# A change to a kernel

A Trainium2 kernel in raw Bass. Each change is traced through the code before it is run; then its result is given, and at the end why.

## The inputs

From the reference program:

~~~python
D_MODEL = 1024
BATCH = 1
SEQ = 1024
DEPTH = 1
HEAD_DIM = 64
D_ATTN = D_MODEL // 2
N_HEADS = D_ATTN // HEAD_DIM
DILATED_GROUPS = ((128, 1), (512, 4), (2048, 16))
N_GROUPS = len(DILATED_GROUPS)
N_QKV = 3 * N_GROUPS * N_HEADS * HEAD_DIM
D_HYENA = D_MODEL // 2
HYENA_ORDER = 2
FILTER_EMB = 33
FILTER_WIDTH = 64
DECAY_TARGET = 1e-2
FAST_DECAY_PCT = 0.3
SLOW_DECAY_PCT = 1.5
N_IN = N_QKV + D_ATTN + 3 * D_HYENA + D_HYENA + 2 * D_MODEL
DEEPNORM_ALPHA = (2 * DEPTH) ** 0.25
DEEPNORM_BETA = (8 * DEPTH) ** -0.25
LN_EPS = 1e-5
D_MIX = D_MODEL
SSM_WIDTH = D_MIX // 2
SSM_GROUP = 16
SSM_GROUPS = SSM_WIDTH // SSM_GROUP
SSM_STATE = 64
MLA_HEADS = 4
QK_NOPE = 128
QK_ROPE = 64
QK_DIM = QK_NOPE + QK_ROPE
V_HEAD = 128
MLA_WIDTH = MLA_HEADS * V_HEAD
Q_LORA = 256
KV_LORA = 128
PLE_DIM = 256
ROPE_THETA = 10000.0
Q_BLOCK = 128
RMS_EPS = 1e-6
DT_MIN = 1e-3
DT_MAX = 1e-1
MAX_POS_OFFSET = 4096
DEEPNORM_ALPHA_2 = (2 * DEPTH) ** 0.25
D_IN = sum(IN_SPLITS)
def setup_inputs(seed=0):
    out = dict(first_inputs(seed))
    for name, value in second_inputs(seed + 1).items():
        if name != "x":
            out[name + "_2"] = value
    return out
def setup_inputs(seed=0):
    import zlib
    import numpy as np
    out = dict(_drawn_inputs(seed))
    spreads = {}
    factors = {'b_ada': 4.304,
     'b_in': 5.459,
     'conv_b': 4.704,
     'filt_bias': 3.695,
     'b_out': 8.0,
     'ln_b': 5.656,
     'ln_emb_b_2': 2.901,
     'a_re_2': 64.0,
     'a_im_2': 64.0,
     'log_dt_2': 64.0,
     'b_re_2': 64.0,
     'b_im_2': 64.0,
     'c_re_2': 64.0,
     'c_im_2': 64.0,
     'w_glu_2': 7.655,
     'b_glu_2': 64.0,
     'q_norm_g_2': 8.0,
     'kv_norm_g_2': 8.0,
     'ln_b_2': 2.841}
    for name, (base, spread) in spreads.items():
        noise = np.random.default_rng([zlib.crc32(name.encode()), seed]).standard_normal(out[name].shape)
        drawn = base * np.exp(spread * noise) if base else spread * noise
        out[name] = __import__('jax').numpy.asarray(drawn.astype(out[name].dtype))
    for name, factor in factors.items():
        out[name] = (out[name] * factor).astype(out[name].dtype)
    return out
~~~

## The kernel

This version passes the check below. Parts that the changes do not touch are left out, as marked.

~~~python
import math
from contextlib import ExitStack
from dataclasses import dataclass
from typing import Callable
import numpy as np
import concourse.bass as bass
from concourse import mybir
fp32 = mybir.dt.float32
fp32r = mybir.dt.float32r
i32 = mybir.dt.int32
ALU = mybir.AluOpType
ACT = mybir.ActivationFunctionType
AX = mybir.AxisListType
P = 128
# ... lines 15 to 17 left out
KT = D // P
NT = S // P
HD = 64
CH = 512
N_QKV = 4608
COL_GATTN = N_QKV
COL_HY = COL_GATTN + CH
COL_R = COL_HY + 4 * CH
# ... lines 26 to 52 left out
def shape_constants():
# ... lines 54 to 63 left out
    out["deltas"] = np.abs(np.linspace(math.log(1e-2) / 1.5, math.log(1e-2) / 0.3, CH, dtype=f32))
# ... lines 65 to 94 left out
        self.PS = self.ctx.enter_context(nc.psum_tensor("banks", [P, 8, 512], fp32))
# ... lines 96 to 104 left out
    def at(self, off, *dims):
        assert off + int(np.prod(dims)) <= ARENA, (off, dims)
        return self.shaped(self.A[:, off:off + int(np.prod(dims))], dims)
# ... lines 108 to 174 left out
def front(K):
    nc, io, PS = K.nc, K.io, K.PS
    flat = lambda banks: banks.rearrange("p a b -> p (a b)")
    tile = lambda slot, i, n=1: K.at(SLOT[slot] + CH * i, n * CH)
    def two(a, b):
        (sa, i), (sb, j) = a, b
        first, step = SLOT[sa] + CH * i, SLOT[sb] + CH * j - SLOT[sa] - CH * i
        assert step >= CH and first + 2 * step <= ARENA
        return K.A[:, first:first + 2 * step].rearrange("p (t c) -> p t c", t=2)[:, :, 0:CH]
    both = lambda slot, i: K.at(SLOT[slot] + CH * i, 2, CH)
# ... lines 185 to 191 left out
    late = K.at(SLOT[5] + 4 * CH, 2, 2, CH)
    gate_row, gate_bias, cond = K.at(SLOT[5] + 7 * CH, 256), K.at(SLOT[5] + 6 * CH, 256), K.at(SLOT[5] + 6 * CH + 256, KT, 32)
    o = HT_HI
    mod = K.at(o, CH); o += CH
    w4_first, bias_first = K.at(SLOT[5], CH), K.at(SLOT[5] + CH, CH)
# ... lines 197 to 202 left out
    w4_late, delta, bias_late, tcol = K.at(o, CH), K.at(o + CH, CH), K.at(o + 2 * CH, CH), K.at(o + 3 * CH, 16)
    w4, bias_rows, h3 = [w4_late, w4_first], [bias_late, bias_first], gate
    z_rows, x1_rows = K.at(SLOT[6], NT, CH), K.at(SLOT[5], NT, CH)
# ... lines 206 to 209 left out
    K.h_parts = [(K.part(f"h{c}_hi", HT_HI + 2 * S * c, 2, S), K.part(f"h{c}_rest", HT + 2 * S * c, 2, S)) for c in range(KT // 2)]
# ... lines 211 to 213 left out
    spilled = nc.dram_tensor("filter_spectra", (2, P, 8 * CH), fp32, kind="Internal").ap()
# ... lines 215 to 220 left out
    def spectrum(order, l):
        if order == 0:
            return K.at(SLOT[1] + 2 * CH * l, 2, CH)
        return K.at(SLOT[2] + 2 * CH * l if l < 4 else SLOT[5] + 2 * CH * (l - 4), 2, CH)
# ... lines 225 to 228 left out
    def inverse_tiles(l):
        slot, i = ((4, 4), (4, 6), (4, 0), (4, 2), (3, 0), (3, 2), (3, 4), (3, 6))[l]
        return K.at(SLOT[slot] + CH * i, 2, CH)
# ... lines 232 to 236 left out
    with ExitStack() as ctx:
# ... lines 238 to 255 left out
        def _(sp):
# ... lines 257 to 286 left out
            def load_filter(a):
                for d in range(2):
                    c0 = a * 1024 + d * CH
                    sp.dma_start(w4[a][HD * d:HD * d + HD, :], io["filt_w4"][0, :, c0:c0 + CH]).then_inc(filt_in, 16)
# ... lines 291 to 313 left out
            sp.dma_start(K.at(SLOT[2], 8 * CH), spilled[0]).then_inc(h1_in, 16)
# ... lines 315 to 317 left out
            sp.dma_start(K.at(SLOT[5], 8 * CH), spilled[1]).then_inc(h1_in, 16)
# ... lines 319 to 333 left out
        def _(pool):
# ... lines 335 to 352 left out
            for n in range(2):
                pool.wait_ge(hs_ready, 4 * (n + 1))
                pool.dma_start(spilled[n], K.at(SLOT[1 + n], 8 * CH)).then_inc(spill_out, 16)
# ... lines 356 to 358 left out
        def _(pe):
# ... lines 360 to 397 left out
            def modulation(pair):
                for i in (2 * pair, 2 * pair + 1):
                    pe.wait_ge(wada_in[i], 16)
                if pair:
                    pe.wait_ge(mod_taken, pair)
                for k in range(KT):
                    for q in range(4):
                        last = nc.tensor.matmul(PS[32 * q:32 * q + 32, 2, 0:256], cond[:, k, :], wada[2 * pair + q // 2][:, k, q % 2 * 256:q % 2 * 256 + 256],
# ... lines 406 to 532 left out
        def _(act):
# ... lines 534 to 548 left out
            def modulation_rows(pair):
                act.wait_ge(mod_done, pair + 1)
                dst = mod[:, pair * 256:(pair + 1) * 256] if pair < 2 else gate_row
                nc.scalar.copy(dst, PS[:, 2, 0:256]).then_inc(mod_taken, 1)
# ... lines 553 to 558 left out
            def take_columns(n):
                act.wait_ge(tr_done, n + 1)
                nc.scalar.copy(hT[:, n % 8, n // 8 * 512:(n // 8 + 1) * 512], PS[:, 4 + n % 3, :]).then_inc(xt_taken, 1)
# ... lines 562 to 568 left out
            def round_h(n):
                h, c = n // 4, n % 4
                half = slice(h * 512, (h + 1) * 512)
# ... lines 572 to 575 left out
                nc.scalar.copy(K.h_parts[c][0][:, :, half], hT[:, 2 * c:2 * c + 2, half]).then_inc(h_hi, 1)
            def take_spectrum(stage, l):
# ... lines 578 to 582 left out
                nc.scalar.copy(K.at(SLOT[1] + 2 * CH * l, 2 * CH), flat(PS[:, 4 + 2 * (l % 2):6 + 2 * (l % 2), :])).then_inc(hs_ready, 1)
            def round_weights(T):
                act.wait_ge(w_in[T % 2], 16 * (T // 2 + 1))
                nc.scalar.copy(w_parts[T % 2][0], w_slots[:, T % 2, :]).then_inc(w_hi, 1)
            def take_rows(T):
# ... lines 588 to 591 left out
                for h in range(2):
                    last = nc.scalar.copy(dst[:, 4 * h:4 * h + 4, c * P:(c + 1) * P], PS[:, 2 * (T % 2) + h, :].rearrange("p (i c) -> p i c", c=P))
                last.then_inc(row_ready, 1)
            def take_projection(T):
# ... lines 596 to 608 left out
                for h in range(2):
                    act.wait_ge(proj_mm, 2 * T + h + 1)
                    half = slice(h * 512, (h + 1) * 512)
                    src = PS[:, 2 * (T % 2) + h, :]
                    if T < GHY:
                        dst = ub if T < X2 else x2[:, T - X2, :]
                        last = nc.scalar.activation(dst[:, half], src, ACT.Identity, bias=hyc[:, T:T + 1], scale=cols1[:, 84 + T:85 + T])
                    elif T < 16:
                        last = nc.scalar.activation(ghy[T - GHY][:, half], src, ACT.Silu, bias=bias)
                    else:
                        t, dst = T - 16, pair_dest[T - 16][:, half]
# ... lines 620 to 625 left out
            def take_inverse(a, l):
# ... lines 627 to 630 left out
                if a == 0:
                    nc.scalar.copy(dst, src).then_inc(iv_ready, 1)
                else:
                    for c in range(2):
                        last = nc.scalar.copy(dst.rearrange("p a (c b) -> p c a b", b=P)[:, 2 * c:2 * c + 2],
# ... lines 636 to 642 left out
            for n, name in enumerate(("filt_b1", "filt_b2", "filt_b3", "filt_freq")):
# ... lines 644 to 703 left out
        def _(dve):
# ... lines 705 to 834 left out
            def rest_of_h(n):
                h, c = n // 4, n % 4
                hi, lo = K.h_parts[c]
                half = slice(h * 512, (h + 1) * 512)
                dve.wait_ge(h_hi, n + 1)
                nc.vector.tensor_tensor(lo[:, :, half], hT[:, 2 * c:2 * c + 2, half], hi[:, :, half].bitcast(fp32), ALU.subtract).then_inc(h_rest, 1)
# ... lines 841 to 865 left out
            b_hy, taps = cols1[:, COL_HY // P:COL_HY // P + 12], [cols1[:, 72 + 12 * j:84 + 12 * j] for j in range(3)]
            axpy(edge[:, :, 0], taps[0], -1.0, b_hy, ALU.mult)
            axpy(edge[:, :, 1], taps[2], -1.0, b_hy, ALU.mult)
            link(nc.vector.tensor_tensor(hyc, taps[1], b_hy, ALU.mult))
# ... lines 870 to 944 left out
            for c in range(4):
                blocks = lambda v: v.rearrange("p (a b) -> p a b", b=P)
                yc = K.at(SLOT[6], 8, CH)[:, :, c * P:(c + 1) * P]
# ... lines 948 to 969 left out
VECS = 1408 + 64
STEPS = VECS + 7 * D
def dilated_attention(K):
    nc, io, PS = K.nc, K.io, K.PS
# ... lines 974 to 1044 left out
    with ExitStack() as ctx:
# ... lines 1046 to 1058 left out
        def _(sp):
# ... lines 1060 to 1086 left out
            for n, v in enumerate((io["b_out"][0], io["ln_g"][0], io["ln_b"][0], io["ln_emb_g_2"], io["ln_emb_b_2"])):
# ... lines 1088 to 1120 left out
        def _(pe):
# ... lines 1122 to 1134 left out
            def value_rows(j, n):
# ... lines 1136 to 1139 left out
                for i, v in enumerate(V_JOBS[n]):
# ... lines 1141 to 1143 left out
            def scores(j, u):
# ... lines 1145 to 1151 left out
                for g in ((1, 2) if strided else (0,)):
                    for h, head in enumerate(heads):
# ... lines 1154 to 1170 left out
            def values(j, u):
# ... lines 1172 to 1179 left out
                for b, v in enumerate(blocks):
# ... lines 1181 to 1241 left out
        def _(act):
            def round_weights(T):
                act.wait_ge(w_in[T % 2], 16 * ((T - TILES - 1) // 2 + 1))
                nc.scalar.copy(w_parts[T % 2][0], w_slots[:, T % 2, :]).then_inc(w_hi, 1)
            def round_branch_weights(m):
# ... lines 1247 to 1249 left out
                nc.scalar.copy(wy_parts[m % 2][0], wy_slots[:, m % 2, :]).then_inc(w_hi, 1)
# ... lines 1251 to 1276 left out
            def take_output(j, q):
                act.wait_ge(pv_done, UNITS * j + 4 * q + 4)
                nc.scalar.copy(oT[:, 1 - q // 2, q % 2 * 512:(q % 2 + 1) * 512], PS[:, 4 + q % 2, :]).then_inc(o_ready, 1)
            round_weights(TILES + 1)
            act.wait_ge(K.yhy_out, 16)
            for j in range(pairs):
# ... lines 1283 to 1301 left out
                if j == 0:
                    act.wait_ge(sel_in, 32)
                    nc.scalar.copy(sel[0:36, :, :], sel_raw[0:36, :, :]).then_inc(sel_ready, 1)
                    act.wait_ge(sel_ready, 1)
                nc.scalar.copy(wrow[0:36, :], flat(PS[0:36, 4:6, :])).then_inc(wrow_hi, 1)
                for n in more[18:20]:
                    take_projection(n)
            def round_branch(raw, parts, c):
                nc.scalar.copy(parts[c][0], raw[c]).then_inc(y_hi, 1)
# ... lines 1311 to 1357 left out
        def _(dve):
# ... lines 1359 to 1452 left out
            for m in range(32):
                k, half = m % 16 // 2, slice(m % 2 * 512, (m % 2 + 1) * 512)
# ... lines 1455 to 1458 left out
                out = merged[:, k, half]
# ... lines 1460 to 1462 left out
                else:
                    gate = gates[k][:, half]
# ... lines 1465 to 1484 left out
            self.statistics(row, h)
        self.link(nc.vector.bn_aggr(st[:, 12:14], st[:, 0:12]))
        self.link(nc.vector.tensor_scalar(st[:, 14:15], st[:, 13:14], 1e-5, None, ALU.add), self.var)
        self.dve.wait_ge(self.std, self.var.n)
        self.link(nc.vector.reciprocal(st[:, 15:16], st[:, 15:16]))
        self.link(nc.vector.scalar_tensor_tensor(row, row, st[:, 12:13], gamma, ALU.subtract, ALU.mult))
        self.link(nc.vector.scalar_tensor_tensor(row, row, st[:, 15:16], beta, ALU.mult, ALU.add), *([final] if final else []))
TC = 8
NCH = S // TC
S5M, QTAP, S5S = VECS, VECS + 4096, 10688
S5T, S5W, S5TMP, S5U, S5X, S5G, S5B = 28032, 32128, 36224, 38272, 42368, 46464, 50560
EARLY = 28544
def output_and_states(K):
    nc, io, PS = K.nc, K.io, K.PS
    vec = K.at(VECS, 5, D)
    xin = K.at(VECS + 5 * D, 2, D)
    work = K.at(VECS + 7 * D, 2, D)
    stat = K.at(S5T, 16)
    gate, merged, ident, cols2 = K.at(GATE, D), K.at(MERGED, KT, S), K.at(IDENT, P), K.at(COLS2, 64)
    wout = K.at(WOUT, KT, D)
    x2r, x2T = K.at(X2R, NT, D), K.at(X2T, KT, S)
    x_class = io["x"][0].rearrange("(n r) d -> n r d", r=8)
    xs = K.at(S5X, 32, TC, 16)
    yg = K.at(S5T, TC, CH)
    QR, QN = K.at(QTAP, 16, 9, 16), K.at(QTAP + 2304, 16, 9, 16)
    Tc, Ts = K.at(S5T, 16, NCH), K.at(S5T + 2048, 16, NCH)
# ... lines 1511 to 1517 stand in the diff
    kB, C = K.at(S5B, 2, 16, 16), K.at(S5B + 512, 2, 16, 16)
    pw, rev = K.at(S5B + 1024, 2, 9, 16), K.at(S5B + 1312, 2, 8, 16)
    braw, dskip = K.at(S5B + 1568, 2, 16, 16), K.at(S5B + 2080, CH)
    o = S5S
    ldt = K.at(STEPS, 32)
    names = ("dt", "arg", "magarg", "kk", "mag", "rho", "den", "nr", "kre", "kim", "ta", "tb", "abre", "abim", "arg2")
    v = {}
    for n in names:
        v[n] = K.at(o, 16); o += 16
    args = K.at(o, 4, 16); o += 64
    trig = K.at(o, 4, 16); o += 64
    assert o <= X2T
    are, aim = cols2[:, 0:16], cols2[:, 16:32]
    wlat, lat, squares, ss = K.at(LATW, KT, 448), K.at(LAT, NT, 448), K.at(LATS + 16, 384), K.at(LATS, NT, 2)
    K.x2_rows = nc.dram_tensor("x2_rows", (P, NT * D), fp32, kind="Internal").ap()
    over_c = lambda a: a.unsqueeze(2).to_broadcast([P, 16, 16])
    y_bank = [2, 3, 4, 5, 6, 7, 2, 3]
    with ExitStack() as ctx:
        s = lambda n: K.sem("os_" + n)
        x_in, mm, t_read, x_used, order = [s("x_in0"), s("x_in1")], s("mm"), s("t_read"), s("x_used"), s("order")
        var, std, row_ready, tr, tr_taken = s("var"), s("std"), s("row"), s("tr"), s("tr_taken")
        rows_out, lat_in, lat_mm, lat_ready = s("rows_out"), s("lat_in"), s("lat_mm"), s("lat")
        wxs_in, b_in, c_in, ds_in, aorder = s("wxs_in"), s("b_in"), s("c_in"), s("ds_in"), s("aorder")
        c_tr, c_ready, xs_mm, xs_ready, u_tr, u_ready = s("c_tr"), s("c_ready"), s("xs_mm"), s("xs_ready"), s("u_tr"), s("u_ready")
        dt_ready, arg_ready, trig_ready = s("dt"), s("arg"), s("trig")
        wt_ready, w_tr, w_ready, kb_ready, k_mm, k_ready, m_clear, toeplitz = s("wt"), s("w_tr"), s("w"), s("kb"), s("k_mm"), s("k"), s("m_clear"), s("toeplitz")
# ... lines 1544 to 1547 left out
        def _(pool):
            pool.wait_ge(w_tr, 8)
            nc.gpsimd.memset(K.at(S5M, 4096), 0.0).then_inc(m_clear, 1)
            second.remainders(pool)
        @block.sync
        def _(sp):
            def load_class(r):
                if r >= 2:
                    sp.wait_ge(x_used, r - 1)
                sp.dma_start(xin[:, r % 2, :], x_class[:, r, :]).then_inc(x_in[r % 2], 16)
            def spill(r):
                sp.wait_ge(row_ready, r + 1)
                sp.dma_start(K.x2_rows[:, r * D:(r + 1) * D], x2r[:, r, :]).then_inc(rows_out, 16)
            load_class(0)
            load_class(1)
            for n, name in enumerate(("b_re_2", "b_im_2")):
                sp.dma_start(braw[:, n, :, :], io[name][0].rearrange("(j g) p c -> (g p) j c", g=2)).then_inc(b_in, 16)
            for n, name in enumerate(("c_re_2", "c_im_2")):
                rows = io[name][0].rearrange("(q g) c p -> (g c) q p", q=4)
                for dup in range(2):
                    sp.dma_start(craw[:, n, :, dup * 64:dup * 64 + 64], rows).then_inc(c_in, 16)
            sp.dma_start(dskip, bcast_rows(io["d_skip_2"][0])).then_inc(ds_in, 16)
            for r in range(2, 4):
                load_class(r)
            sp.dma_start(wxs, io["w_in_2"][0, :, 0:CH].rearrange("(k p) n -> p k n", p=P)).then_inc(wxs_in, 16)
            for r in range(4, NT):
                load_class(r)
                spill(r - 4)
            for r in range(4, NT):
                spill(r)
# ... lines 1578 to 1587 stand in the diff
            def out_rows(r):
                if r >= 2:
                    pe.wait_ge(t_read, r - 1)
                for k in range(KT):
                    if r == 0:
                        pe.wait_ge(K.wout_in[k], 16)
                    for h in range(2):
                        last = nc.tensor.matmul(PS[:, 2 * (r % 2) + h, :], merged[:, k, r:S:8], wout[:, k, h * 512:(h + 1) * 512],
                                                start=(k == 0), stop=(k == KT - 1))
                last.then_inc(mm, 1)
            def to_columns(r):
                pe.wait_ge(row_ready, r + 1)
                for g in range(2):
                    n = 2 * r + g
                    if n >= 4:
                        pe.wait_ge(tr_taken, n - 3)
                    for i in range(4):
                        k = 4 * g + i
                        last = nc.tensor.transpose(PS[:, 4 + n % 4, i * P:(i + 1) * P], x2r[:, r, k * P:(k + 1) * P], ident)
                    last.then_inc(tr, 1)
            def inputs(t):
                if t == 0:
                    pe.wait_ge(wxs_in, 16)
                pe.wait_ge(tr_taken, 2 * t + 2)
                if t < 4:
                    pe.wait_ge(t_read, 7 if t < 2 else 8)
                if t >= 6:
                    pe.wait_ge(xs_ready, t - 5)
                for k in range(KT):
                    last = nc.tensor.matmul(PS[:, t % 6, :], x2T[:, k, t:S:TC], wxs[:, k, :], start=(k == 0), stop=(k == KT - 1))
# ... lines 1618 to 1621 left out
                    to_columns(r - 2)
            inputs(0)
            inputs(1)
            to_columns(NT - 2)
            inputs(2)
            to_columns(NT - 1)
            pe.wait_ge(c_in, 64)
            pe.wait_ge(tr_taken, 2 * NT)
            for n in range(2):
                for q in range(4):
                    last = nc.tensor.transpose(PS[:, 6 + n, q * P:(q + 1) * P], craw[:, n, q, :], ident)
            last.then_inc(c_tr, 1)
            for t in range(3, TC):
                inputs(t)
            pe.wait_ge(xs_ready, TC)
            pe.wait_ge(c_ready, 1)
            for n in range(8):
                q, g2 = n // 2, n % 2
                for i in range(4):
                    g = 2 * (4 * q + i) + g2
                    last = nc.tensor.transpose(PS[:, n, i * P:(i + 1) * P], xs[:, g, :, :], ident)
                last.then_inc(u_tr, 1)
            pe.wait_ge(wt_ready, 1)
            for n in range(8):
                pe.wait_ge(u_ready, n + 1)
                q, ri = n // 2, n % 2
                for i in range(4):
# ... lines 1649 to 1665 stand in the diff
                    for g2 in range(2):
                        half = slice(64 * g2, 64 * g2 + 64)
                        last = nc.tensor.matmul(PS[half, n, i * P:(i + 1) * P], W[:, j, ri, half], U[:, g2, j, :], start=True, stop=True)
                last.then_inc(v_mm, 1)
            def latents(i):
                if i >= 2:
                    pe.wait_ge(lat_ready, i - 1)
                for k in range(KT):
                    last = nc.tensor.matmul(PS[:, i % 2, 0:448], x2T[:, k, i * P:(i + 1) * P], wlat[:, k, :], start=(k == 0), stop=(k == KT - 1))
                last.then_inc(lat_mm, 1)
            def outputs(q):
                pe.wait_ge(h_ready, q + 1)
                if q < 3:
                    pe.wait_ge(v_read, 2 + q)
                else:
                    pe.wait_ge(y_ready, 2)
                out = lambda g2, i: PS[:, y_bank[2 * q + g2], i * P:(i + 1) * P]
                for i in range(4):
                    j = 4 * q + i
                    for g2 in range(2):
                        nc.tensor.matmul(out(g2, i), U[:, g2, j, :], M[:, g2, j, :], start=True, stop=False)
                    for state, taps in ((G[0], QR), (G[1], QN)):
                        for g2 in range(2):
                            half = slice(64 * g2, 64 * g2 + 64)
                            last = nc.tensor.matmul(out(g2, i), state[half, j, :], taps[half, j, 1:9, :], start=False, stop=(taps is QN))
                            if i == 3 and taps is QN:
                                last.then_inc(y_mm, 1)
            pe.wait_ge(lat_in, 16)
# ... lines 1694 to 1700 stand in the diff
                    latents(4 + 2 * q)
                    latents(5 + 2 * q)
            second.products(pe)
        @block.scalar
        def _(act):
            def take_columns(r):
                for g in range(2):
                    n = 2 * r + g
                    act.wait_ge(tr, n + 1)
                    nc.scalar.copy(x2T[:, 4 * g:4 * g + 4, r:S:8], PS[:, 4 + n % 4, :].rearrange("p (a b) -> p a b", b=P)).then_inc(tr_taken, 1)
            def deviation(n):
                act.wait_ge(var, n + 1)
                nc.scalar.activation(stat[:, 15:16], stat[:, 14:15], ACT.Sqrt).then_inc(std, 1)
            def take_inputs(t):
                act.wait_ge(xs_mm, t + 1)
                nc.scalar.copy(xs[:, :, t, :], PS[:, t % 6, :].rearrange("p (g c) -> p g c", c=16)).then_inc(xs_ready, 1)
            act.wait_ge(dt_ready, 1)
            nc.scalar.activation(v["dt"], v["dt"], ACT.Exp).then_inc(aorder, 1)
            act.wait_ge(arg_ready, 1)
            nc.scalar.activation(v["mag"], v["magarg"], ACT.Exp)
            nc.scalar.activation(v["rho"], v["magarg"], ACT.Exp, scale=float(TC))
            nc.scalar.activation(trig, args, ACT.Sin).then_inc(trig_ready, 1)
            for r in range(NT):
                if r >= 2:
                    take_columns(r - 2)
                if r >= 1:
                    deviation(2 * r - 1)
                deviation(2 * r)
            take_inputs(0)
            deviation(2 * NT - 1)
            take_inputs(1)
            take_columns(NT - 2)
            take_inputs(2)
            take_columns(NT - 1)
            for t in range(3, TC):
                take_inputs(t)
            for n in range(8):
                act.wait_ge(u_tr, n + 1)
                if n == 0:
                    act.wait_ge(xs_mm, TC)
                nc.scalar.copy(U[:, n % 2, 4 * (n // 2):4 * (n // 2) + 4, :], PS[:, n, :].rearrange("p (a b) -> p a b", b=P)).then_inc(u_ready, 1)
# ... lines 1742 to 1750 stand in the diff
                if i >= 1:
                    act.wait_ge(lat_ready, i)
                nc.scalar.activation(squares[:, 0:256], PS[:, i % 2, 0:256], ACT.Square, accum_out=ss[:, i, 0:1])
                nc.scalar.activation(squares[:, 256:384], PS[:, i % 2, 256:384], ACT.Square, accum_out=ss[:, i, 1:2])
                nc.scalar.copy(lat[:, i, :], PS[:, i % 2, 0:448]).then_inc(lat_ready, 1)
                if i == 0:
                    act.wait_ge(v_mm, 8)
                if i < 4:
                    second.round_columns(i)
                if i == 4:
                    second.round_columns(7)
            for k in range(4, 7):
                second.round_columns(k)
            act.wait_ge(h_ready, 4)
            second.round_weights(act, 0)
            for q in range(4):
                act.wait_ge(y_ready, 2 * q + 2)
                nc.scalar.activation(yg[:, :, q * P:(q + 1) * P].rearrange("p t (g c) -> p g t c", c=16), xs[:, 8 * q:8 * q + 8, :, :],
                                     ACT.Gelu_apprx_tanh).then_inc(gelu_done, 1)
            second.evictions(act)
        @block.vector
        def _(dve):
            chain = Count(order)
            def link(ins, signal=chain):
                signal.by(ins)
                dve.wait_ge(signal.sem, signal.n)
# ... lines 1777 to 1788 left out
            def poles():
# ... lines 1790 to 1795 left out
                link(nc.vector.tensor_scalar(v["arg2"], v["arg"], float(TC), None, ALU.mult))
                for n, (src, quarter) in enumerate(((v["arg"], 0.0), (v["arg"], 0.25), (v["arg2"], 0.0), (v["arg2"], 0.25))):
# ... lines 1798 to 1803 left out
            def powers():
# ... lines 1805 to 1812 left out
                while n < TC:
                    last_power = lambda ri: pw[:, ri, n:n + 1, :].to_broadcast([P, n, 16])
# ... lines 1815 to 1827 left out
            def input_factors():
                dve.wait_ge(b_in, 32)
                complex_product(kB[:, 0, :, :], kB[:, 1, :, :], braw[:, 0, :, :], braw[:, 1, :, :], over_c(v["kre"]), over_c(v["kim"]), small)
            def reversed_powers():
                for ri in range(2):
                    for t in range(TC):
                        chain.by(nc.vector.tensor_copy(rev[:, ri, t, :], pw[:, ri, TC - 1 - t, :]))
# ... lines 1835 to 1863 left out
            complex_product(WTr, WTi, over_s(kB[:, 0, :, :]), over_s(kB[:, 1, :, :]), by_jsc(rev[:, 0, :, :]), by_jsc(rev[:, 1, :, :]), whole,
                            signal=Count(wt_ready))
            dve.wait_ge(c_tr, 1)
            for ri in range(2):
                src = PS[:, 6 + ri, :].rearrange("p (j g c) -> p j g c", g=2, c=16)
                chain.by(nc.vector.tensor_copy(C[0:64, ri, :, :], src[0:64, :, 0, :]))
                last = nc.vector.tensor_copy(C[64:128, ri, :, :], src[64:128, :, 1, :])
                if ri == 1:
# ... lines 1872 to 1875 left out
            for j0 in (0, 8):
                js = slice(j0, j0 + 8)
                over_m = lambda a: a.unsqueeze(2).to_broadcast([P, 8, 9, 16])
                by_jmc = lambda a: a.rearrange("p m j -> p j m")[:, js, :].unsqueeze(3).to_broadcast([P, 8, 9, 16])
                complex_product(QR[:, js, :, :], QN[:, js, :, :], over_m(C[:, 0, js, :]), over_m(C[:, 1, js, :]),
                                by_jmc(pw[:, 0, :, :]), by_jmc(pw[:, 1, :, :]), K.at(S5TMP, 8, 9, 16), negate_imaginary=True,
                                signal=chain if j0 == 0 else Count(kb_ready))
            link(nc.vector.tensor_copy(Ts[:, :, 0], trig[:, 2, :]))
            link(nc.vector.tensor_copy(Tc[:, :, 0], trig[:, 3, :]))
            n = 1
            while n < NCH:
                last_power = lambda a: a[:, :, n - 1:n].to_broadcast([P, 16, n])
                complex_product(Tc[:, :, n:2 * n], Ts[:, :, n:2 * n], Tc[:, :, 0:n], Ts[:, :, 0:n], last_power(Tc), last_power(Ts),
                                K.at(S5TMP, 16, n))
                n *= 2
            dve.wait_ge(u_tr, 8)
            dve.wait_ge(ds_in, 16)
            link(nc.vector.tensor_tensor(xs, xs, dskip.rearrange("p (g c) -> p g c", c=16).unsqueeze(2).to_broadcast([P, 32, TC, 16]), ALU.mult))
            for q in range(4):
                js = slice(4 * q, 4 * q + 4)
                dve.wait_ge(v_mm, 2 * q + 2)
                vr, vi = (PS[:, 2 * q + ri, :].rearrange("p (a b) -> p a b", b=NCH) for ri in range(2))
                c, sn_ = Tc[:, js, :], Ts[:, js, :]
                for n, (a, b) in enumerate(((vr, c), (vi, sn_), (vi, c), (vr, sn_))):
                    ins = nc.vector.tensor_tensor(tmp[:, n, :, :], a, b, ALU.mult)
                    if n < 3:
                        chain.by(ins)
                    else:
                        ins.then_inc(v_read, 1)
                dve.wait_ge(v_read, q + 1)
# ... lines 1906 to 1912 stand in the diff
                        chain.by(nc.vector.tensor_tensor_scan(G[ri][:, j, :], v["rho"][:, j:j + 1].to_broadcast([P, NCH]), tmp[:, 2 * ri, i, :], 0.0,
                                                              ALU.mult, ALU.add))
                dve.wait_ge(order, chain.n)
                gr, gi = G[0][:, js, 0:NCH - 1], G[1][:, js, 0:NCH - 1]
                c, sn_ = Tc[:, js, 0:NCH - 1], Ts[:, js, 0:NCH - 1]
                for n, (a, b) in enumerate(((gr, c), (gi, sn_), (gi, c), (gr, sn_))):
                    chain.by(nc.vector.tensor_tensor(tmp[:, n, :, 0:NCH - 1], a, b, ALU.mult))
                dve.wait_ge(order, chain.n)
                chain.by(nc.vector.tensor_tensor(G[0][:, js, 1:NCH], tmp[:, 0, :, 0:NCH - 1], tmp[:, 1, :, 0:NCH - 1], ALU.subtract))
                chain.by(nc.vector.tensor_tensor(G[1][:, js, 1:NCH], tmp[:, 2, :, 0:NCH - 1], tmp[:, 3, :, 0:NCH - 1], ALU.add))
                chain.by(nc.vector.memset(G[0][:, js, 0:1], 0.0))
                nc.vector.memset(G[1][:, js, 0:1], 0.0).then_inc(h_ready, 1)
                dve.wait_ge(h_ready, q + 1)
            for n in range(8):
                q, g2 = n // 2, n % 2
                if n == 4:
                    dve.wait_ge(lat_mm, NT)
                    for k in range(KT):
                        second.rest_of_columns(dve, k)
                dve.wait_ge(y_mm, n + 1)
                for i in range(4):
                    g = 2 * (4 * q + i) + g2
                    dst = xs[:, g, :, :]
                    src = PS[:, y_bank[n], i * P:(i + 1) * P].rearrange("p (t c) -> p t c", c=16)
                    last = nc.vector.tensor_tensor(dst, dst, src, ALU.add)
                last.then_inc(y_ready, 1)
            second.vectors(dve)
# ... lines 1940 to 1955 left out
def project_second(K, gelu_done, y_ready, lat_ready):
    nc, io, PS = K.nc, K.io, K.PS
    ident, cols2, x2T = K.at(IDENT, P), K.at(COLS2, 64), K.at(X2T, KT, S)
    cqT, ckvT, kr_parts = K.at(CQT, 2, S), K.at(CKVT, S), K.part("key_rope", KRT, S)
    K.kr_parts = kr_parts
# ... lines 1961 to 1968 left out
    yg, ygT, ysT, gmT = K.at(YG, TC, CH), K.at(YMT, 4, S), K.at(YST, 4, S), K.at(GMT, 4, S)
# ... lines 1970 to 1977 left out
    w_split = [(K.part(f"p2_w{n}_hi", hi, KT * P), K.part(f"p2_w{n}_rest", raw, KT * P)) for n, (hi, raw) in enumerate(w_places)]
    w_at = lambda T: 0 if T == 0 else 2 - T % 2
    wglu = K.at(SECW + 4 * S, 4, CH)
    places = [S5W + k * S for k in range(4)] + [LATW + k * S for k in range(3)] + [COLUMN7]
    assert COLUMN7 == S5B and COLUMN7 + 2 * S <= S5B + 2080 and S5TMP == YST and LATW + 3 * S <= LAT
    x_parts = [(K.part(f"p2_x{k}_hi", place, S), K.part(f"p2_x{k}_rest", X2T + k * S, S)) for k, place in enumerate(places)]
    y_tr_bank = [0, 1, 2, 3, 6, 7, 0, 1]
    w = io["w_in_2"][0].rearrange("(k p) n -> p k n", p=P)
    col_of = lambda T: CH + T * P if T < 4 else 2 * CH + 448 + (T - 4) * P
# ... lines 1987 to 2016 left out
    def products(pe):
# ... lines 2018 to 2028 left out
        def latent_columns(half):
            pe.wait_ge(rows_ready, 1)
            for n in range(4 * half, 4 * half + 4):
# ... lines 2032 to 2048 left out
        pe.wait_ge(y_ready, 4)
        project(0)
        project(1)
        pe.wait_ge(gelu_done, 4)
        pe.wait_ge(lat_ready, NT)
        for n in range(8):
            c, h = n // 2, n % 2
            if n >= 6:
                pe.wait_ge(y_taken, n - 5)
            for i in range(4):
                last = nc.tensor.transpose(PS[:, y_tr_bank[n], i * P:(i + 1) * P], yg[:, 4 * h + i, c * P:(c + 1) * P], ident)
            last.then_inc(y_tr, 1)
        project(2)
        pe.wait_ge(pos_ready, 1)
        pe.wait_ge(y_taken, 8)
        nc.tensor.transpose(PS[:, 7, 0:NT], posf[0:NT, :], ident[0:NT, 0:NT]).then_inc(pos_tr, 1)
        for n in range(3, 8):
            project(n)
        pe.wait_ge(glu_in, 16)
        pe.wait_ge(pos_taken, 1)
        for n in range(8):
            c, h = n // 2, n % 2
            if n >= 2:
                pe.wait_ge(glu_sig, n - 1)
            for k in range(4):
                last = nc.tensor.matmul(PS[:, 6 + h, :], wglu[:, k, c * P:(c + 1) * P], ygT[:, k, h * 512:(h + 1) * 512], start=(k == 0), stop=(k == 3))
            last.then_inc(glu_mm, 1)
# ... lines 2076 to 2083 stand in the diff
    def round_weights(act, T):
        act.wait_ge(w_in[T % 2], 16 * (T // 2 + 1))
        nc.scalar.copy(w_split[w_at(T)][0], w_raw[w_at(T)]).then_inc(w_hi, 1)
    def evictions(act):
        round_weights(act, 1)
        def take_projection(n):
            T, h = n // 2, n % 2
            if h == 0 and 1 <= T < 7:
                round_weights(act, T + 1)
            act.wait_ge(proj_mm, n + 1)
            dst = (ysT if T < 4 else gmT)[:, T % 4, h * 512:(h + 1) * 512]
            nc.scalar.activation(dst, PS[:, 4 + h, :], ACT.Silu).then_inc(proj_ready, 1)
        def take_latent_columns(n):
            c, h = n // 2, n % 2
            act.wait_ge(l_tr, n + 1)
            dst = (cqT[:, c, :] if c < 2 else ckvT if c == 2 else kr_parts)[:, h * 512:(h + 1) * 512]
            scale = cols2[:, 36 + c:37 + c] if c < 3 else 1.0
            nc.scalar.activation(dst, PS[:, n % 4, :], ACT.Copy, scale=scale).then_inc(l_taken, 1)
        take_projection(0)
        take_projection(1)
        for n in range(8):
            c, h = n // 2, n % 2
            act.wait_ge(y_tr, n + 1)
            dst = ygT[:, c, :].rearrange("p (n t) -> p t n", t=TC)[:, 4 * h:4 * h + 4, :]
            nc.scalar.copy(dst, PS[:, y_tr_bank[n], :].rearrange("p (a b) -> p a b", b=P)).then_inc(y_taken, 1)
        for n in range(2, 8):
            take_projection(n)
# ... lines 2111 to 2131 left out
    def vectors(dve):
# ... lines 2133 to 2138 left out
        def take_rotary_rows(i):
# ... lines 2140 to 2142 left out
            for out, a, b, op in ((0, c, sn, ALU.subtract), (32, sn, c, ALU.add)):
                tt(q1, x[:, :, 0:32], a, ALU.mult)
                tt(q2, x[:, :, 32:64], b, ALU.mult)
                for pair in range(2):
                    ins = nc.vector.tensor_tensor(rope_rows[pair][:, i, :, out:out + 32], q1[:, 2 * pair:2 * pair + 2, :], q2[:, 2 * pair:2 * pair + 2, :], op)
                    if out and pair:
# ... lines 2149 to 2163 left out
        reduced_sine_argument(nc, link, red, ang, kk, 0.25)
        link(nc.vector.memset(t1[:, 0, 0:1], 0.0), args)
        dve.wait_ge(trig_ready, 2)
        for n, width in enumerate((256, 128)):
            link(nc.vector.tensor_scalar(rinv[:, :, n], ss[:, :, n], 1 / width, RMS_EPS, ALU.mult, ALU.add), chain if n == 0 else Count(ms_ready))
        k1, k2 = lat[:, :, 384:416], lat[:, :, 416:448]
        for out, a, b, op in ((0, cos, sin, ALU.subtract), (32, sin, cos, ALU.add)):
            tt(t1, k1, a, ALU.mult)
            tt(t2, k2, b, ALU.mult)
            tt(kr2[:, :, out:out + 32], t1, t2, op)
        link(nc.vector.tensor_copy(kr2[:, :, 64:128], kr2[:, :, 0:64]))
        dve.wait_ge(rms_ready, 1)
        link(nc.vector.reciprocal(rinv, rinv))
        for n, (a, b) in enumerate(((0, 256), (256, 384))):
            tt(lat[:, :, a:b], lat[:, :, a:b], rinv[:, :, n:n + 1].to_broadcast([P, NT, b - a]), ALU.mult,
               chain if n == 0 else Count(rows_ready))
        for n in range(8):
            c, h = n // 2, n % 2
            dve.wait_ge(proj_ready, n + 1)
            dve.wait_ge(y_taken, 8)
            d, y = ysT[:, c, h * 512:(h + 1) * 512], ygT[:, c, h * 512:(h + 1) * 512]
            tt(d, d, y, ALU.mult)
            dve.wait_ge(glu_sig, n + 1)
            nc.vector.tensor_tensor(d, d, sg[:, n % 2, :], ALU.mult).then_inc(ys_ready, 1)
            if n == 4:
                for h in range(2):
# ... lines 2190 to 2197 stand in the diff
QK_SCALE = 192 ** -0.5
def latent_attention(K):
    nc, io, PS = K.nc, K.io, K.PS
    ident = K.at(IDENT, P)
    cqT, ckvT, kr_parts, ymT, gmT = K.at(CQT, 2, S), K.at(CKVT, S), K.kr_parts, K.at(YMT, 4, S), K.at(GMT, 4, S)
    o = ROPE + 512
    orow = K.at(o, NT, P); o += NT * P
    mx, nm, l, rl = (K.at(o + 32 * n, 32) for n in range(4))
    assert o + 128 <= X2T
    def slot(name, base, step):
        return [(K.part(f"ml_{name}{j}_hi", base + step * j, S), K.part(f"ml_{name}{j}_rest", base + step * j + S, S)) for j in range(2)]
    qn, kn, qr = slot("qn", X2T, 4 * S), slot("kn", X2T + 2 * S, 4 * S), slot("qr", SECW, 2 * S)
    vr = K.at(YG, NT, CH)
    wuq, wuk, wuv = K.at(W_UQ, 2, 4, 192), K.at(W_UK, 4, P), K.at(W_UV, 4, P)
    causal, sb, pt = K.at(YGT, S), K.at(YGT + S, 2, S), K.at(SECW + 4 * S, 2, S)
    rope_rows = [K.at(ROPE_ROWS + D * n, NT, 2, 64) for n in range(2)]
    assert SECW + 7 * S <= W_UQ and W_UQ + 1536 <= ARENA
    units = [(h, i) for h in range(MLA_HEADS) for i in range(NT)]
    y_places = [GMT, SECW, GMT + 2 * S, SECW + 2 * S]
    K.y_raw = [K.at(place, 2, S) for place in (YST, YST + 2 * S, YMT, YMT + 2 * S)]
    K.o_raw = [K.at(X2R + 2 * D * i, 2, D) for i in range(4)]
    K.y_parts = [(K.part(f"so_y{i}_hi", y_places[i], 2, S), K.part(f"so_y{i}_rest", place, 2, S))
                 for i, place in enumerate((YST, YST + 2 * S, YMT, YMT + 2 * S))]
    K.o_parts = [(K.part(f"so_o{i}_hi", X2T + 2 * D * i, 2, D), K.part(f"so_o{i}_rest", X2R + 2 * D * i, 2, D)) for i in range(4)]
    LAST = (MLA_HEADS - 1) * NT
    V_BANKS = (0, 1, 2, 3, 6, 7, 2, 3)
# ... lines 2224 to 2248 left out
    with ExitStack() as ctx:
# ... lines 2250 to 2267 left out
        def _(pool):
            for j in range(2):
                nc.gpsimd.memset(qr[j][1][64:128, :].bitcast(fp32), 0.0).then_inc(rest_clear, 1)
            for i in range(2):
                for j, (raw, (hi, lo)) in enumerate(((K.y_raw[i], K.y_parts[i]), (K.o_raw[i], K.o_parts[i]))):
# ... lines 2273 to 2275 left out
        def _(pe):
# ... lines 2277 to 2303 left out
            def project_up(g):
# ... lines 2305 to 2313 left out
                else:
                    for i in range(4):
                        row = rope_rows[h // 2][:, 4 * (n % 2) + i, h % 2, :]
                        for half in (slice(0, 64), slice(64, 128)):
                            last = nc.tensor.matmul(PS[half, 4 + g % 2, i * P:(i + 1) * P], row, ident, start=True, stop=True)
# ... lines 2319 to 2358 left out
        def _(act):
            def take_value_rows(i):
                act.wait_ge(v_mm, i + 1)
                nc.scalar.copy(vr[:, i, :], PS[:, V_BANKS[i], :]).then_inc(v_ready, 1)
            def round_up(g):
                _, h, n, _ = t_jobs[g]
                act.wait_ge(t_done, g + 1)
                nc.scalar.copy(up_parts(h, n)[0], PS[:, 4 + g % 2, :]).then_inc(up_hi, 1)
# ... lines 2367 to 2371 left out
            for step in range(len(units) + 2):
# ... lines 2373 to 2392 left out
                if LAST + 1 <= step < LAST + 5:
                    i, j = divmod(step - LAST - 1, 2)
                    raw, (hi, _) = (K.o_raw[i], K.o_parts[i]) if j else (K.y_raw[i], K.y_parts[i])
                    nc.scalar.copy(hi, raw).then_inc(mix_hi, 1)
        @block.vector
        def _(dve):
# ... lines 2399 to 2402 left out
            def rest_of_up(g):
# ... lines 2404 to 2406 left out
                half = slice(0, 64 if n >= 4 else P)
                nc.vector.tensor_tensor(lo[half, :], PS[half, 4 + g % 2, :], hi[half, :].bitcast(fp32), ALU.subtract).then_inc(t_taken, 1)
# ... lines 2409 to 2418 left out
            for step in range(len(units) + 2):
# ... lines 2420 to 2439 left out
                if step >= 2 and units[step - 2][1] == NT - 1:
                    h = units[step - 2][0]
                    for n, g in enumerate(range(out_job[h], out_job[h] + 2)):
# ... lines 2443 to 2445 left out
def second_output(K):
    nc, io, PS = K.nc, K.io, K.PS
# ... lines 2448 to 2454 left out
    g_parts = [(K.part(f"so_g{k}_hi", X2T + D * k, D), K.part(f"so_g{k}_rest", place, D)) for k, place in enumerate(places)]
# ... lines 2456 to 2463 left out
    with ExitStack() as ctx:
# ... lines 2465 to 2476 left out
        def _(sp):
# ... lines 2478 to 2482 left out
            for n, name in enumerate(("ln_g_2", "ln_b_2")):
# ... lines 2484 to 2576 left out
        def _(act):
            for i in range(2, 4):
                nc.scalar.copy(y_parts[i][0], K.y_raw[i]).then_inc(hi_ready, 1)
                nc.scalar.copy(o_parts[i][0], K.o_raw[i]).then_inc(hi_ready, 1)
            def round_columns(r):
                act.wait_ge(ut, r + 1)
                nc.scalar.copy(u_parts[r % 2][0], flat(PS[:, 2 * (r % 2):2 * (r % 2) + 2, :])).then_inc(u_hi, 1)
            for k in range(KT):
                act.wait_ge(mix_last, k + 1)
                act.wait_ge(wpg_in[k], 16)
                nc.scalar.copy(g_parts[k][0], wpg[k]).then_inc(g_hi, 1)
                if k in (1, 3):
                    round_columns(k // 2)
            def take_side_columns(n):
                act.wait_ge(p_tr, n + 1)
                nc.scalar.copy(p_parts[0][:, n // 2, 4 * (n % 2):4 * (n % 2) + 4, :], PS[:, 6 + n % 2, :].rearrange("p (a b) -> p a b", b=P)).then_inc(p_hi, 1)
            act.wait_ge(wpp_in, 16)
            nc.scalar.copy(wpp_parts[0], wpp).then_inc(wpp_hi, 1)
# ... lines 2595 to 2616 left out
        def _(dve):
# ... lines 2618 to 2623 left out
            for i in range(2, 4):
                for j, (raw, (hi, lo)) in enumerate(((K.y_raw[i], y_parts[i]), (K.o_raw[i], o_parts[i]))):
# ... lines 2626 to 2667 left out
            for h in range(2):
                half = slice(h * 512, (h + 1) * 512)
                dve.wait_ge(sig, NT + h)
                link(nc.vector.tensor_tensor(sg[:, 1, half], PS[:, 6 + h, :], sg[:, 1, half], ALU.mult))
                link(nc.vector.tensor_tensor(row[:, half], row[:, half], sg[:, 1, half], ALU.add))
# ... lines 2673 to 2675 left out
    K = Kernel(nc, io)
# ... lines 2677 to 2703 left out
~~~

## The check

Each version is built for the chip and then run in the instruction-level simulator with its race detector on. The run must end, and the outputs must be finite and agree with the reference within bounds. A version can fail by a data race, a semaphore race, a deadlock, NaN or inf, wrong values, a read of memory that it has not written, or a refusal by the build. The simulator fills memory that was never written with NaN and refuses most reads of bytes that still belong to an earlier tile.

## Change 1, to the kernel above

~~~diff
--- before.py
+++ after.py
@@ -1511,7 +1511,7 @@
     W = K.at(S5W, 16, 2, P)
     M, U = K.at(S5M, 2, 16, P), K.at(S5U, 2, 16, P)
     WTr, WTi = K.at(S5M, 16, 8, 16), K.at(S5M + 2048, 16, 8, 16)
-    wxs, Ksb = K.at(S5U, KT, CH), K.at(S5G, 2, 16, P)
+    wxs, Ksb = K.at(S5U, KT, CH), K.at(S5G, 2, 4, P)
     G = [K.at(S5G, 16, NCH), K.at(S5G + 2048, 16, NCH)]
     tmp = K.at(S5TMP, 4, 4, NCH)
     craw, small = K.at(EARLY, 2, 4, P), K.at(EARLY + 1024, 16, 16)
@@ -1578,10 +1578,12 @@
             sp.wait_ge(rows_out, 16 * NT)
             sp.wait_ge(tr, 2 * NT)
             sp.dma_start(wlat, io["w_in_2"][0, :, 2 * CH:2 * CH + 448].rearrange("(k p) n -> p k n", p=P)).then_inc(lat_in, 16)
-            sp.wait_ge(k_ready, 8)
+            sp.wait_ge(k_ready, 2)
             sp.wait_ge(m_clear, 1)
             for t in range(TC):
-                sp.dma_start(M[16 * t:16 * t + 16, :, :, 16 * t:P], Ksb[0:16, :, :, 0:P - 16 * t]).then_inc(toeplitz, 16)
+                for i in range(4):
+                    sp.dma_start(K.at(S5M, 8, 4, P)[16 * t:16 * t + 16, :, i, 16 * t:P],
+                                 K.at(S5G, 8, P)[32 * i:32 * i + 16, :, 0:P - 16 * t]).then_inc(toeplitz, 16)
             second.loads(sp)
         @block.tensor
         def _(pe):
@@ -1649,17 +1651,19 @@
                     last = nc.tensor.transpose(PS[:, n, i * P:(i + 1) * P], (WTr, WTi)[ri][:, 4 * q + i, :, :], ident)
                 last.then_inc(w_tr, 1)
             pe.wait_ge(kb_ready, 1)
-            for n in range(8):
-                pe.wait_ge(w_ready, n + 1)
-                q, g2 = n // 2, n % 2
+            for g2 in range(2):
+                pe.wait_ge(w_ready, g2 + 1)
                 half = slice(64 * g2, 64 * g2 + 64)
-                for i in range(4):
-                    j = 4 * q + i
-                    nc.tensor.matmul(PS[0:16, n, i * P:(i + 1) * P], kB[half, 0, j, :], QR[half, j, 0:8, :], start=True, stop=False)
-                    last = nc.tensor.matmul(PS[0:16, n, i * P:(i + 1) * P], kB[half, 1, j, :], QN[half, j, 0:8, :], start=False, stop=True)
+                for q in range(4):
+                    for ri, taps in enumerate((QR, QN)):
+                        for i in range(4):
+                            j = 4 * q + i
+                            pair = K.at(S5B + 256 * ri + 16 * j, 32)[half, :]
+                            last = nc.tensor.matmul(PS[32 * i:32 * i + 32, g2, q * P:(q + 1) * P], pair, taps[half, j, 0:8, :],
+                                                    start=(ri == 0), stop=(ri == 1))
                 last.then_inc(k_mm, 1)
             for n in range(8):
-                pe.wait_ge(k_ready, n + 1)
+                pe.wait_ge(w_ready if n >= 2 else k_ready, n + 1)
                 q, ri = n // 2, n % 2
                 for i in range(4):
                     j = 4 * q + i
@@ -1694,7 +1698,7 @@
             pe.wait_ge(v_read, 1)
             for i in range(4):
                 latents(i)
-            pe.wait_ge(toeplitz, 16 * TC)
+            pe.wait_ge(toeplitz, 64 * TC)
             for q in range(4):
                 outputs(q)
                 if q < 2:
@@ -1742,9 +1746,9 @@
             for n in range(8):
                 act.wait_ge(w_tr, n + 1)
                 nc.scalar.copy(W[:, 4 * (n // 2):4 * (n // 2) + 4, n % 2, :], PS[:, n, :].rearrange("p (a b) -> p a b", b=P)).then_inc(w_ready, 1)
-            for n in range(8):
-                act.wait_ge(k_mm, n + 1)
-                nc.scalar.copy(Ksb[0:16, n % 2, 4 * (n // 2):4 * (n // 2) + 4, :], PS[0:16, n, :].rearrange("p (a b) -> p a b", b=P)).then_inc(k_ready, 1)
+            for g2 in range(2):
+                act.wait_ge(k_mm, g2 + 1)
+                nc.scalar.copy(Ksb[:, g2, :, :], PS[:, g2, :].rearrange("p (a b) -> p a b", b=P)).then_inc(k_ready, 1)
             act.wait_ge(rows_out, 16 * NT)
             for i in range(NT):
                 act.wait_ge(lat_mm, i + 1)
@@ -1906,7 +1910,7 @@
                 tt(tmp[:, 0, :, :], tmp[:, 0, :, :], tmp[:, 1, :, :], ALU.add)
                 tt(tmp[:, 2, :, :], tmp[:, 2, :, :], tmp[:, 3, :, :], ALU.subtract)
                 if q == 0:
-                    dve.wait_ge(toeplitz, 16 * TC)
+                    dve.wait_ge(toeplitz, 64 * TC)
                 for ri in range(2):
                     for i in range(4):
                         j = 4 * q + i
@@ -2076,8 +2080,8 @@
             project(8 + n)
             if n in (3, 4):
                 latent_columns(n - 3)
-            if n >= 5:
-                for i in ((0, 1), (2, 3, 4), (5, 6, 7))[n - 5]:
+            if n in (5, 6):
+                for i in range(4 * n - 20, 4 * n - 16):
                     rotary_rows(i)
     def round_columns(k):
         nc.scalar.copy(x_parts[k][0], x2T[:, k, :]).then_inc(x_hi, 1)
@@ -2190,8 +2194,8 @@
                     dve.wait_ge(l_taken, 7 + h)
                     rows = kr_parts[64:128, h * 512:(h + 1) * 512]
                     nc.vector.tensor_tensor(rows, PS[64:128, 2 + h, :], rows.bitcast(fp32), ALU.subtract).then_inc(key_rest, 1)
-            if n >= 5:
-                for i in ((0, 1), (2, 3, 4), (5, 6, 7))[n - 5]:
+            if n in (5, 6):
+                for i in range(4 * n - 20, 4 * n - 16):
                     take_rotary_rows(i)
     return SecondProjection(loads, remainders, products, round_columns, round_weights, evictions, rest_of_columns, vectors)
 MLA_HEADS, ROPE_D = 4, 64
~~~

### Trace

1. Hunks in order.
 - `Ksb` shrinks from [2,16,P] (4096 columns) to [2,4,P] (1024 columns) at `S5G`.
 - SP waits `k_ready` 2 instead of 8, and each of the 8 Toeplitz DMAs becomes four.
 - The PE K matmuls now fill banks 0 and 1, with `i` on partitions 32i to 32i+32. `k_mm` counts to 2. The following V loop waits `k_ready` for n<2 and `w_ready` for n>=2.
 - PE and DVE wait `toeplitz` 64·TC.
 - ACT makes two full-bank copies into `Ksb`.
 - Rotary rows move to 0..3 at n=5 and 4..7 at n=6, on PE and on DVE.

2. Operands of the K matmul. `kB` is `K.at(S5B, 2, 16, 16)`, so `kB[:, ri, j, :]` starts at S5B+256ri+16j. `pair` starts there and is 32 wide: block j, then block j+1. At ri=0, j=15 the second half is `kB[:,1,0,:]`. At ri=1, j=15 it runs over S5B+496..528, and the last 16 columns are `C[:,0,0,:]`. Are those written? `C[0:64, ri]` and `C[64:128, ri]` are both copied by DVE before the `complex_product` that signals `kb_ready`, which PE waits for. They are finite data, already written.

3. Shapes and placement. lhsT is [64,32], rhs is [64,8,16], and the output is 32 partitions by 128 columns in fp32. Output starts are 0, 32, 64 and 96; `modulation` uses the same 32-partition outputs. Contraction starts are 0 or 64. Both sets are legal starts. The output stays inside one bank: q·128+128 is at most 512.

4. Accumulation bits. The order is q, then ri, then i. The Trainium skill's PSUM page has `first_mm` clear the bank over the quadrants written only. For q=0: start on quadrants 0,1,2,3, then the stop matmuls on 0,1,2,3. Does the start for i=1 clear the group of i=0? It is another quadrant, so no. The start of q=1 on quadrant 0 comes after the q=0 pair there has finished. Its clearing touches finished sums only and leaves their data. The groups are sound. Row tiles: g2=0 (rows 0-63) writes bank 0 and g2=1 (rows 64-127) writes bank 1, so two row tiles never share a bank here.

5. Bank reuse.
 - Bank 0 held transposes for n=0, evicted at `w_ready` 1; `pe.wait_ge(w_ready, g2 + 1)` covers g2=0 with 1 and g2=1 with 2.
 - V loop: n=0 writes bank 0 after `k_ready` 1, n=1 writes bank 1 after `k_ready` 2.
 - n=2 writes bank 2 after `w_ready` 3, and n=7 writes bank 7 after `w_ready` 8. Those copies are both the last readers of their banks and the writers of the `W` slices used.
 - For n=0 and 1 the `W` slices are covered by the earlier waits of 1 and 2.

6. ACT side. All eight `w_ready` copies precede the `k_mm` waits; none of them depends on `k_mm`, only on `w_tr`. PE issues all `w_tr` work before the K matmuls. No cycle forms. The copy reads `PS[:, g2, :]`: 4 quadrants × 4 q × 128 columns, all 128 partitions and 512 columns written. `k_mm` sits on the last matmul, and matmuls complete in program order.

7. `Ksb` now covers partitions 16..127 as well. Does that hit live data? `xs` ends at 42368+4096=46464=S5G, and `Ksb` ends at 47488, below S5B=50560. `G` fills all partitions of S5G..S5G+4096 shortly afterwards, so nothing that outlives this stage can sit there. Any earlier reader on PE precedes `k_mm`. The placements of `WOUT`, `MERGED` and `LATW` are left out. `wlat` on those bytes would already have been broken by the old, wider writes and by `G`.

8. Toeplitz mapping. The old entry is M[g2, j] with j=4q+i. `K.at(S5M, 8, 4, P)` has flat index (4·g2+q)·4+i = 16·g2+4q+i, the same block. Source `K.at(S5G, 8, P)` has index 4·g2+q, and rows 32i..32i+16 hold block j's 16 channels. t=0: 128 columns; t=3: destination 48..128, source 0..80; t=7: destination 112..128, source 0..16. The junk rows 32i+16..32i+31 are never read. Destinations are disjoint over t and i.

9. Counts: 8·4·16 = 512 = 64·8. Both printed waits take the full total, so partial increments of several DMAs cannot satisfy them early. DVE writes `G` over `Ksb` only after that wait at q=0. PE reads `M` after its own wait.

10. What did `k_ready` 8 order that 2 does not? `k_ready` 2 needs `k_mm` 2, the last K matmul, and follows all `w` copies on ACT. The same set of work is finished. `m_clear` still orders Pool's memset, which follows `w_tr` 8, before the DMAs. `second.loads(sp)` therefore starts behind equal facts.

11. Rotary indices: n=5 gives range(0,4), n=6 gives range(4,8). Every i runs once, in the same order on both engines. Deadlock question: at n=5 DVE has already issued `ys_ready` 6 before it takes rows. PE needs project(13) before rows 0..3, and project(14) before rows 4..7. Signals that ACT may need from DVE for the double buffer `sg` reach 6 by then, enough for the last sigmoid if it waits two back. The ACT loop is left out, but no printed dependency closes a cycle.

12. Rotary memory and banks. The body of `rotary_rows`, with its banks and waits, is left out, as is `ROPE_ROWS`. Rows 5..7 can now be written before project(15) has read its operands. Rows 0..4 were already written before that in the passing order, and each pair's region is one contiguous D columns. A clash would have to touch only rows 5..7's columns. `latent_columns(0)` covers c=0 and 1, all of `cqT`, before any rotary row under either schedule. DVE's reads of banks 2 and 3 at n=4 precede all its takes. Nothing printed makes the move unsafe; the hidden part stays a residual risk.

13. Weighing: the riskiest new access is the 32-wide `pair` with quadrant outputs. It is closed by the `kb_ready` wait and the per-quadrant start/stop order. Index maps and semaphore totals agree. The only open risk is the rotary timing in unseen lines. The forecast is that the version passes.

Verdict before the run: it passes the check (chance of passing: 83 in 100).

### Result

The version passed the check. It also gave the right result on a Trainium2 chip.

## Why change 1 passed

A near version failed with a semaphore race:

~~~text
SemaphoreRace: DVE (I-11996) waits for semaphore $150 os_toeplitz >= 128, which can be met by SP (I-9755) (incremented it to 16), SP (I-9756) (incremented it to 32), SP (I-9757) (incremented it to 48), SP (I-9758) (incremented it to 64), SP (I-9759) (incremented it to 80), SP (I-9760) (incremented it to 96), SP (I-9761) (incremented it to 112), SP (I-9762) (incremented it to 128) and also by SP (I-9770) (incremented it to 256), SP (I-9771) (incremented it to 272), SP (I-9772) (incremented it to 288), SP (I-9773) (incremented it to 304), SP (I-9774) (incremented it to 320), SP (I-9775) (incremented it to 336), SP (I-9776) (incremented it to 352), SP (I-9777) (incremented it to 368): on hardwa [cut]
~~~

From that version to this one:

~~~diff
--- before.py
+++ after.py
@@ -1699,5 +1699,5 @@
             for i in range(4):
                 latents(i)
-            pe.wait_ge(toeplitz, 16 * TC)
+            pe.wait_ge(toeplitz, 64 * TC)
             for q in range(4):
                 outputs(q)
@@ -1911,5 +1911,5 @@
                 tt(tmp[:, 2, :, :], tmp[:, 2, :, :], tmp[:, 3, :, :], ALU.subtract)
                 if q == 0:
-                    dve.wait_ge(toeplitz, 16 * TC)
+                    dve.wait_ge(toeplitz, 64 * TC)
                 for ri in range(2):
                     for i in range(4):
~~~

The easiest place to break was the `toeplitz` total. The old loop issued 8 DMAs of 16, so `16 * TC` = 128 was everything. The new loop issues 8·4 = 32 DMAs, 512 in all, and both waits now ask for `64 * TC` = 512. That value needs every increment, so it has only one way to be met.

The near version kept 128 in both waits. Its message names the DVE wait `os_toeplitz >= 128`, which increments up to 128 can meet and so can later ones (256 to 368). Sixteen engine completions per DMA can mix between DMAs in flight, so 128 does not even prove that the first eight DMAs landed. Behind the DVE wait, the scans write `G[0]` from `S5G`, over the `Ksb` bytes that later DMAs still read. Behind the PE wait, `outputs` reads `M`. The rule comes from the message, and the Trainium skill's DMA page agrees that DMAs in flight on one semaphore can fill each other's counts.

The rest holds too. Each `pair` matmul writes its own 32-partition quadrant and finishes start and stop before the next `q`. `C`, which the last `pair` runs into, is written before `kb_ready`. Destination index 16·g2+4q+i is the old block j.

The trace in hindsight. The forecast was right. Step 9 decided it: 8·4·16 = 512 = 64·8, full total at both waits, so no partial count can satisfy them. It also named the `G` over `Ksb` overwrite that the wait guards. One claim in step 12 is false: a clash need not touch only the columns of rows 5..7. Rows 2 and 3 moved from n=6 to n=5, so they can now be written before project(14) has read its operands, and their columns had to be considered too. Recounted: `Ksb` ends at 46464+1024 = 47488; `pair` at ri=1, j=15 covers S5B+496 to S5B+528; t=3 maps source 0..80 to 48..128. Steps 11 and 12 rested on left-out lines (the ACT sigmoid loop, the body of `rotary_rows`, `ROPE_ROWS`), and step 7 on unprinted placements. The simulator pass and the right chip result settle those doubts for the runs made.

To carry over. When one DMA is split into several on the same semaphore, recount the increments and check that every wait guarding the whole batch, on each engine, asks for the new full total. An old total becomes an intermediate value that different DMAs can meet, unless the later increments are ordered after the wait or after the increments it counted.
